# A change to a kernel

A Trainium2 kernel in raw Bass. Each change is traced through the code before it is run; then its result is given, and at the end why.

## The inputs

From the reference program:

~~~python
D_MODEL = 1024
BATCH = 1
SEQ = 512
DEPTH = 2
N_EVEN = (DEPTH + 1) // 2
N_ODD = DEPTH // 2
MIX_WIDTH = D_MODEL
EPS = 1e-6
HG_DIM = 128
HG_WIDTH = MIX_WIDTH // 2
HG_HEADS = HG_WIDTH // HG_DIM
DA_HEAD_DIM = 64
DA_V_DIM = 2 * DA_HEAD_DIM
DA_WIDTH = MIX_WIDTH - HG_WIDTH
DA_HEADS = DA_WIDTH // DA_V_DIM
DA_QK_WIDTH = DA_HEADS * 2 * DA_HEAD_DIM
Q_BLOCK = 128
GLA_HEADS = 4
GLA_DK = MIX_WIDTH // 2 // GLA_HEADS
GLA_DV = MIX_WIDTH // GLA_HEADS
GLA_GATE_RANK = 16
GLA_TAU = 16.0
CHUNK = 64
N_GROUPS = 4
EXPERTS_PER_GROUP = 4
N_EXPERTS = N_GROUPS * EXPERTS_PER_GROUP
TOP_K = 2
D_EXPERT = D_MODEL // 2
EVEN_SIZES = (HG_WIDTH, HG_WIDTH, HG_WIDTH, HG_WIDTH, DA_QK_WIDTH, DA_QK_WIDTH, DA_WIDTH)
EVEN_IN = 3584
ODD_SIZES = (GLA_HEADS * GLA_DK, GLA_HEADS * GLA_DK, GLA_HEADS * GLA_DV, MIX_WIDTH, GLA_GATE_RANK)
ODD_IN = 3088
kernel_name = 'hybrid_hgrn2_diffattn_gla_hmoe'
~~~

The reference program's inputs, by name, type and shape:

~~~text
x: float32 [1, 512, 1024]
attn_norm: float32 [2, 1024]
ffn_norm: float32 [2, 1024]
even_w_in: float32 [1, 1024, 3584]
even_w_out: float32 [1, 1024, 1024]
hg_lb_logits: float32 [1, 512]
hg_o_norm: float32 [1, 128]
da_q_norm: float32 [1, 64]
da_k_norm: float32 [1, 64]
da_lambda: float32 [1, 4, 64]
da_subln: float32 [1, 128]
odd_w_in: float32 [1, 1024, 3088]
gla_w_alpha: float32 [1, 16, 512]
gla_b_alpha: float32 [1, 512]
gla_o_norm: float32 [1, 256]
odd_w_out: float32 [1, 1024, 1024]
moe_w_group: float32 [2, 1024, 4]
moe_b_group: float32 [2, 4]
moe_w_router: float32 [2, 4, 1024, 4]
moe_b_router: float32 [2, 4, 4]
moe_w_gate: float32 [2, 16, 1024, 512]
moe_w_up: float32 [2, 16, 1024, 512]
moe_w_down: float32 [2, 16, 512, 1024]
~~~

## The kernel

This version passes the check below. Parts that the changes do not touch are left out, as marked.

~~~python
from contextlib import ExitStack
import concourse.bass as bass
from concourse import mybir
F32 = mybir.dt.float32
F32R = mybir.dt.float32r
I32 = mybir.dt.int32
U8 = mybir.dt.uint8
ALU = mybir.AluOpType
ACT = mybir.ActivationFunctionType
AX = mybir.AxisListType.X
P = 128
EPS = 1e-6
NEG = -1e30
class PsumBanks:
# ... lines 15 to 17 left out
        self.last = [None] * 8
        self.uses = {}
    def plan(self, key, banks):
        s = banks[0]
        before = sorted({self.last[b] for b in banks if self.last[b] is not None})
        self.count[s] += 1
        self.uses[key] = (s, self.count[s], before)
        for b in banks:
            self.last[b] = (s, self.count[s])
# ... lines 27 to 35 left out
    def acquire_in_loop(self, pe, key, i):
        s, n, _ = self.uses[key]
        pe.wait_ge(self.free[s], i + (n - 1))
    def wait_full(self, eng, key, i=0):
        s, n, _ = self.uses[key]
        eng.wait_ge(self.full[s], i + n)
    def filled(self, key):
        return self.full[self.uses[key][0]]
    def freed(self, key):
        return self.free[self.uses[key][0]]
class Chain:
    def __init__(self, eng, sem):
        self.eng, self.sem, self.n, self.i, self.per = eng, sem, 0, None, 0
# ... lines 49 to 61 left out
def build(nc, t):
    x_in = t["x"]
    B, T, D = x_in.shape
    NT = T // P
# ... lines 66 to 68 left out
    NH = 4
    DK = P
    DVS = (t["hg_o_norm"].shape[1], t["gla_o_norm"].shape[1])
    DA_D = t["da_q_norm"].shape[1]
    RANK = t["gla_w_alpha"].shape[1]
    NG, EPG = t["moe_w_group"].shape[2], t["moe_w_router"].shape[3]
    NE = NG * EPG
    NR = NG + NE
    DE = t["moe_w_gate"].shape[3]
    CAP = 96
    NX = (2 * T - 1) // CAP
    NB = NE + NX
    NBC = 32
    FULLS = T // CAP
    GC = 512
# ... lines 84 to 90 stand in the diff
    ODD = [("q", 0), ("k", 1), ("v", 2), ("v2", 3), ("g", 4), ("g2", 5)]
    MIX = [EVEN, ODD]
# ... lines 93 to 117 stand in the diff
                steps.append(("out", l, i))
            if 0 <= i - 1 < NT:
                steps.append(("oT", l, i - 1))
            if 0 <= i - 2 < NT:
                steps.append(("wo", l, 0, i - 2))
        for i in range(NT + 3):
            if i < NT:
                steps.append(("wo", l, 1, i))
# ... lines 126 to 132 left out
    def norm_steps(n):
        steps = []
# ... lines 135 to 143 left out
    NBK = [NH * dv // GC for dv in DVS]
    ctx = ExitStack()
    with ctx:
        base = nc.sbuf_base
        base += -base % 64
        cursor = [base]
        def at(name, shape, dt, offset):
            return nc.alloc_sbuf_tensor_at(name, shape, dt, offset=offset)
# ... lines 152 to 156 left out
        def sb(name, shape, dt=F32):
            o = cursor[0]
            cursor[0] += size_of(shape, dt)
            return at(name, shape, dt, o)
        def sem(name):
            return ctx.enter_context(nc.semaphore(name))
# ... lines 163 to 165 left out
        etmp = sb("exp_tmp", [P, 2, GC])
        ident = sb("ident", [P, P])
        masks = sb("level_masks", [P, LEVELS + 1, P], U8)
# ... lines 169 to 171 left out
        reset = sb("scan_reset", [P, T], U8)
# ... lines 173 to 177 left out
        lb = sb("lower_bound", [P, 4 * NH])
# ... lines 179 to 182 left out
        lamv = sb("lambda_vecs", [P, 4 * DA_D])
        lam = sb("lambda", [P, 4])
        balpha = sb("b_alpha", [P, NH])
        walpha = sb("w_alpha", [P, NH * DK])
# ... lines 187 to 192 stand in the diff
        el = sb("exp_last", [P, NH, NT])
        mx = sb("score_max", [P, 2, 2])
# ... lines 195 to 198 left out
        arena = cursor[0]
        h = sb("h", [P, NT, D])
        hT = sb("hT", [P, KD, T])
        Q = sb("Q", [P, NH, T])
# ... lines 203 to 209 stand in the diff
        S_at = cursor[0]
        S0 = sb("S0", [P, 2, NH, DVS[0]])
        stag = sb("da_stage", [P, 2, GC])
        assert cursor[0] <= nc.sbuf_usable_end
        dq_at = S_at - 2 * NH * T * 4
# ... lines 215 to 220 stand in the diff
        wgt = at("wgt", [P, 2, T], F32, w_at + 4 * T * 4)
        wgtT = at("wgtT", [P, 2, T], F32, w_at + 6 * T * 4)
        cursor[0] = arena + 2 * NT * D * 4
# ... lines 224 to 239 left out
        for name, shape in dict(
            L=[NT, NR], gmax=[NT], cand=[NT, NG], m=[NT], ohg=[NT, NG], eg=[NT, NG], gsum=[NT], sel=[NT, EPG, NG],
            xl=[NT, EPG], m1=[NT], oh1=[NT, EPG], xl2=[NT, EPG], m2=[NT], oh2=[NT, EPG], e2=[NT], den=[NT],
            wt=[2, NT], OH=[2, NT, NE], M=[NT, NE], R=[NT, NE], N=[NE], nx=[NE], off=[NE], q=[NT, NE], j=[NT, NE],
            b=[NT, NE], tA=[NT, NE], bc=[2, NT], jc=[2, NT], sl=[2, NT], ein=[16, NE], ein2=[16, NE], eidf=[16],
        ).items():
# ... lines 246 to 258 left out
        PS = ctx.enter_context(nc.psum_tensor("PS", [P, 8, GC], F32))
        hbuf = [nc.dram_tensor(f"h_rows{l}", (T, D), F32).ap() for l in range(NL)]
        ybuf = [nc.dram_tensor(f"y_rows{l}", (NB * CAP, D), F32).ap() for l in range(NL)]
        bk = PsumBanks([sem(f"bank{b}_full") for b in range(8)], [sem(f"bank{b}_free") for b in range(8)])
# ... lines 263 to 270 left out
        v_step, a_step = sem("vector_step"), sem("scalar_step")
        sq_done, mean_ready, root_ready = sem("sq_done"), sem("mean_square_ready"), sem("root_ready")
# ... lines 273 to 285 stand in the diff
        lam_s, lam_e = sem("lambda_sums"), sem("lambda_exps")
        h_stored = sem("h_stored")
# ... lines 288 to 298 left out
        ov_gathered = [sem(f"further_gathered{l}") for l in range(NL)]
        ov_pe = [sem(f"further_by_tensor{l}") for l in range(NL)]
# ... lines 301 to 320 stand in the diff
                    reader[first_group[l] + [k for k, _ in MIX[l]].index(s[2])] = s
                    if s[2] not in ("dq", "dk"):
                        qkv_no[s] = len(qkv_no) + 1
# ... lines 324 to 331 stand in the diff
                elif kind == "out":
                    if s[2] < NT - 1:
                        bk.plan(("dS", l, s[2]), [4, 5][:NBK[l]])
                    bk.plan(s, [6, 7][:NBK[l]])
                elif kind == "da":
                    i = s[2]
                    if i < NT * NH:
                        bk.plan(("score", i), [4, 5] if i % 2 == 0 else [2, 3])
# ... lines 340 to 357 left out
        def bank(key):
            return PS[:, bk.uses[key][0], :]
        def expert_loop(eng, body, link=None):
# ... lines 361 to 387 left out
            return SPLITS * ((3 * NE - 2) * l + pos - 2) + part + 1
        def parts(l, p0, par, part):
# ... lines 390 to 395 stand in the diff
            def place_free(n, b=0):
                if n - 3 in reader:
# ... lines 398 to 401 left out
            def cols(w, c):
# ... lines 403 to 407 left out
            for l in range(NL):
# ... lines 409 to 416 left out
                def load(name, e, dst, done):
                    src = t["moe_w_" + name][l, bass.ds(e, 1)].rearrange("a (k p) n -> p (a k) n", p=P)
                    if name == "down":
                        dst = dst.rearrange("p (k c) n -> p k (c n)", c=2)
                    sp.dma_start(dst, src).then_inc(done, 16)
# ... lines 422 to 478 left out
        def _(pool):
            pool.memset(ident[:], 0.0).then_inc(consts, 1)
# ... lines 481 to 510 left out
            roots = [0]
            def power(dst):
                roots[0] += 1
                pool.wait_ge(mean_ready, roots[0])
                pool.tensor_tensor(dst, dst, neghalf[:, 0:dst.shape[-1]], ALU.pow).then_inc(root_ready, 1)
            for l in range(NL):
                for s in STEPS[l]:
# ... lines 518 to 524 stand in the diff
                    for part in range(SPLITS):
                        pool.wait_ge(w_hi, high_count(l, pos, part))
                        w, hi, lo = parts(l, pos, 0, part)
                        pool.tensor_tensor(lo, w, hi.bitcast(F32), ALU.subtract).then_inc(w_lo_first, 1)
# ... lines 529 to 544 left out
                    gather_outputs(l, NE)
        @block.scalar
# ... lines 547 to 560 stand in the diff
                if n:
                    sc.wait_ge(h_ready, NT * n)
                w = t["attn_norm"] if n % 2 == 0 else t["ffn_norm"]
                param(normw[:], w[n // 2:n // 2 + 1, :].broadcast_to([P, D]), nw_loaded)
# ... lines 565 to 572 left out
            def row_stat(n, i):
                if etmp_uses[0]:
                    sc.wait_ge(etmp_free, etmp_uses[0])
                act_(etmp[:].rearrange("p a b -> p (a b)"), x[:, i], ACT.Square,
                     accum_out=xss[:, i:i + 1]).then_inc(sq_done, 1)
                sc.wait_ge(sq_done, NT * n + i + 1)
            def head_norm(key, dv):
# ... lines 580 to 583 left out
                act_(etmp[:, 0:nbk], z, ACT.Square).then_inc(e_ready, 1)
# ... lines 585 to 592 left out
            for l in range(NL):
                for s in STEPS[l]:
                    kind = s[0]
                    if kind == "x":
                        _, n, i = s
# ... lines 598 to 602 left out
                    elif kind in ("hT", "oT"):
# ... lines 604 to 609 left out
                        sc.sem_inc(bk.freed(key), 1)
                        if kind == "hT" and i == NT - 1:
                            if s[1] + 1 < 2 * NL:
                                load_norm(s[1] + 1)
                            if s[1] == 0:
                                sc.wait_ge(lam_s, 1)
                                act_(lam[:, 0:2], lam[:, 2:4], ACT.Exp).then_inc(lam_e, 1)
                                param(balpha[:], t["gla_b_alpha"][0].rearrange("(h p) -> p h", p=P), par2)
                                param(walpha[0:RANK, :], t["gla_w_alpha"][0], par2)
                                param(wa[:], t["odd_w_in"][0][:, NH * 2 * DK + 2 * D:].rearrange(
                                    "(k p) n -> p k n", p=P), par2)
                            if s[1] == 2:
# ... lines 622 to 633 stand in the diff
                        z = bank(s)
                        if what in ("dq", "dk"):
                            take_etmp()
                            act_(etmp[:, 0], z, ACT.Square).then_inc(e_ready, 1)
                        else:
                            if what == "f":
                                link(act_(C[:, u], z, ACT.Sigmoid))
                                link(act_(K[:, u], z, ACT.Sigmoid, scale=-1.0))
                            elif what == "q" and l == 0:
                                link(act_(Q[:, u], z, ACT.Silu))
                            elif what in ("g", "g2"):
                                c0 = GC if what == "g2" else 0
                                link(act_(G[:, u, c0:c0 + GC], z, ACT.Silu))
                            elif what == "v":
                                link(act_(h[:, u, 0:GC], z, ACT.Copy))
# ... lines 649 to 655 stand in the diff
                        what, u = s[2:]
                        bk.wait_full(sc, s)
                        dst, w = (dqT, dqw) if what == "dq" else (dkT, dkw)
                        link(act_(dst[:, :, u * P:(u + 1) * P], bank(s).rearrange("p (h n) -> p h n", h=NH),
# ... lines 660 to 687 stand in the diff
                        head_norm(s, DVS[l])
# ... lines 689 to 692 left out
                    elif kind == "da":
                        i = s[2]
                        j = i - 2
                        if 0 <= j < NT * NH:
# ... lines 697 to 701 left out
                            sc.sem_inc(bk.freed(key), 1)
                        if i < NT * NH:
# ... lines 704 to 708 left out
                            for c in range(2):
                                link(act_(prob[:, i % 2, c, 0:n], PS[:, s0 + c, 0:n], ACT.Exp, scale=DASCALE,
                                          bias=nb[:, i % 2, c:c + 1], accum_out=sm[:, i % 2, c:c + 1]))
                            sc.sem_inc(p_ready, 1)
                            sc.sem_inc(bk.freed(("score", i)), 1)
# ... lines 714 to 716 left out
                def high(p0, b=0, par=0):
                    wait_loaded(sc, l, p0, b, par)
                    for part in range(SPLITS):
                        w, hi, _ = parts(l, p0, par, part)
                        act_(hi, w, ACT.Copy).then_inc(w_hi, 1)
# ... lines 722 to 724 left out
                act_(rt["eg"][:], rt["eg"][:], ACT.Exp).then_inc(r_eg, 1)
                sc.wait_ge(r_x2, l + 1)
                act_(rt["e2"][:], rt["e2"][:], ACT.Exp).then_inc(r_e2, 1)
                def rows_T(b, par):
                    key = ("xgT", l)
                    bk.wait_full(sc, key, b)
                    act_(xgTh[:, par].rearrange("p (g k) n -> p g (k n)", g=2), PS[:, 4:6, 0:4 * CAP], ACT.Copy).then_inc(xgTh_ready, 1)
                def silu(b):
# ... lines 733 to 737 left out
                    sc.sem_inc(bk.freed(("gate", l)), 1)
                def block_act(b, par):
                    is_int = isinstance(b, int)
                    last = is_int and b == NE - 1
# ... lines 742 to 763 left out
                    sc.sem_inc(bk.freed(key), 1)
# ... lines 765 to 774 left out
                with sc.If(more > 0):
                    with sc.Fori(0, NX) as b:
# ... lines 777 to 782 left out
                        act_(ex[0:CAP], PS[0:CAP, 0, :], ACT.Silu).then_inc(ov_act[l], 1)
# ... lines 784 to 795 left out
        def _(pe):
            pe.wait_ge(consts, 11)
            n_st = 0
            for l in range(NL):
# ... lines 800 to 802 left out
                for s in STEPS[l]:
                    kind = s[0]
                    if kind in ("hT", "oT"):
# ... lines 806 to 812 left out
                        for g in range(2):
                            k = (*s, g)
                            bk.acquire(pe, k)
                            for c in range(4):
                                d = (4 * g + c) * P
                                ins = pe.transpose(bank(k)[:, c * P:(c + 1) * P], src[:, i, d:d + P], ident[:])
                            ins.then_inc(bk.filled(k), 1)
                    elif kind == "alpha":
# ... lines 821 to 824 left out
                        bk.acquire(pe, s)
# ... lines 826 to 831 stand in the diff
                            bk.acquire(pe, key)
                            pe.matmul(bank(key), walpha[0:RANK, u * P:(u + 1) * P], aT[0:RANK, :], start=True,
                                      stop=True).then_inc(bk.filled(key), 1)
                    elif kind in ("proj", "half"):
                        _, _, what, u = s
                        s = ("proj", *s[1:])
                        g = n_g + [k for k, _ in MIX[l]].index(what)
# ... lines 839 to 859 left out
                    elif kind == "dT":
                        n_st += 1
                        pe.wait_ge(st_ready, n_st)
                        bk.acquire(pe, s)
                        for c in range(NH):
                            ins = pe.transpose(bank(s)[:, c * P:(c + 1) * P],
# ... lines 866 to 898 stand in the diff
                            key = ("dS", l, i)
                            pe.wait_ge(keT_ready, (NT - 1) * l + i + 1)
# ... lines 901 to 907 stand in the diff
                        o_ = PS[:, 6:6 + NBK[l], :].rearrange("p a b -> p (a b)")
                        if i:
                            pe.wait_ge(S_ready, (NT - 1) * l + i)
                        for c in range(NH):
                            ins = pe.matmul(o_[:, c * dv:(c + 1) * dv], AT[:, i, c], h[:, i, c * dv:(c + 1) * dv],
# ... lines 913 to 917 left out
                    elif kind == "da":
                        i = s[2]
                        if i == 0:
                            pe.wait_ge(daT, 2 * NT)
                            pe.wait_ge(QKV_a, qkv_no[("proj", 0, "dv", 3)])
# ... lines 923 to 955 left out
                    elif kind == "wo":
                        _, _, c, i = s
# ... lines 958 to 994 left out
                for k in range(2 * NT):
# ... lines 996 to 998 left out
                    ins.then_inc(bk.filled(key) if k == 2 * NT - 1 else idx_step, 1)
# ... lines 1000 to 1037 left out
                def block_pe(b, par):
                    is_int = isinstance(b, int)
                    last = is_int and b == NE - 1
# ... lines 1041 to 1069 left out
                pe.wait_ge(bk.freed(("down", l)), bk.uses[("down", l)][1] + NE - 1)
# ... lines 1071 to 1097 left out
        @block.vector
        def _(ve):
# ... lines 1100 to 1106 stand in the diff
            def rsqrt(dst, sums, n):
                roots[0] += 1
                ts(dst, sums, 1.0 / n, EPS, ALU.mult, ALU.add).then_inc(mean_ready, 1)
                ve.wait_ge(root_ready, roots[0])
            def head_norm(key, dv, outer, dst):
                z = PS[:, bk.uses[key][0]:bk.uses[key][0] + NH * dv // GC, :].rearrange("p a b -> p (a b)")
# ... lines 1113 to 1115 left out
                ve.sem_inc(etmp_free, 1)
# ... lines 1117 to 1122 left out
                ve.sem_inc(bk.freed(key), 1)
            def constants():
                link(ve.memset(AT[:], 0.0))
                link(ve.memset(reset[:], 1.0))
                link(ve.memset(reset[:].rearrange("p (i j) -> p i j", j=P)[:, :, 0], 0.0))
                ve.wait_ge(par1, 16 * 8)
                link(tt(lb[:, NH:2 * NH], lb[:, 0:NH], lb[:, 0:NH], ALU.subtract))
                link(ts(lb[:, NH:2 * NH], lb[:, NH:2 * NH], 1.0, None, ALU.add))
                link(ve.reciprocal(lbt[:, 0], lb[:, NH:2 * NH]))
# ... lines 1132 to 1138 stand in the diff
                    ins = red(lam[:, 2 + c:3 + c], v[:, 2 * c], AX, ALU.add)
                    if c == 0:
# ... lines 1141 to 1143 left out
                link(ts(subw[:], subw[:], 1.0 - LAM0, None, ALU.mult))
                ve.wait_ge(consts, 11)
                link(tt(xx[:], ii[:], jj[:], ALU.bitwise_xor))
                link(tt(m1_[:], ii[:], jj[:], ALU.is_gt))
                for s in range(LEVELS):
# ... lines 1149 to 1156 stand in the diff
                    if kind == "h":
                        _, n, i = s
# ... lines 1159 to 1162 left out
                        ve.wait_ge(sq_done, NT * n + i + 1)
                        rsqrt(xrs[:, i:i + 1], xss[:, i:i + 1], D)
                        stt(h[:, i], x[:, i], xrs[:, i:i + 1], normw[:], ALU.mult, ALU.mult).then_inc(h_ready, 1)
# ... lines 1166 to 1174 left out
                    elif kind in ("hT", "oT"):
# ... lines 1176 to 1180 left out
                        ve.sem_inc(bk.freed(key), 1)
                        if s == ("hT", 0, NT - 1):
                            constants()
                    elif kind == "alpha":
                        link(ve.memset(AT[:], 0.0))
                        ve.wait_ge(par2, 16 * 4)
                        bk.wait_full(ve, s)
# ... lines 1188 to 1206 stand in the diff
                        if what in ("g", "g2"):
                            ve.wait_ge(QKV_a, qkv_no[s])
                            c0 = GC if what == "g2" else 0
                            dv = DVS[l]
                            gd = G[:, u, c0:c0 + GC].rearrange("p (h n) -> p h n", n=dv)
                            link(tt(gd, gd, onw[:, 0:dv].unsqueeze(1).broadcast_to([P, GC // dv, dv]), ALU.mult))
# ... lines 1213 to 1276 stand in the diff
                        if i < NT - 1:
                            key = ("dS", l, i)
# ... lines 1279 to 1281 left out
                            ds_ = PS[:, 4:4 + NBK[l], :].rearrange("p a b -> p (a b)")
# ... lines 1283 to 1291 left out
                            ve.sem_inc(bk.freed(key), 1)
                        head_norm(s, dv, lambda c: G[:, i, c * dv:(c + 1) * dv], G[:, i, 0:NH * dv])
                    elif kind == "da":
# ... lines 1295 to 1299 left out
                        if i < NT * NH:
# ... lines 1301 to 1307 left out
                            ts(nb[:, i % 2], mx[:, i % 2], -DASCALE, None, ALU.mult).then_inc(nb_ready, 1)
                        i -= 1
                        if 0 <= i < NT * NH:
# ... lines 1311 to 1313 left out
                            else:
                                bk.wait_full(ve, ("inter", 0, NT - 2))
# ... lines 1316 to 1319 left out
                            stt(wgt[:, i % 2, 0:n], prob[:, i % 2, 1, 0:n], rs[:, i % 2, 1:2], wgt[:, i % 2, 0:n],
                                ALU.mult, ALU.add).then_inc(wgt_ready, 1)
# ... lines 1322 to 1325 left out
                    elif kind == "wo":
                        _, _, c, i = s
# ... lines 1328 to 1330 left out
                        ve.sem_inc(bk.freed(s), 1)
# ... lines 1332 to 1338 left out
                ve.sem_inc(bk.freed(key), 1)
# ... lines 1340 to 1382 left out
                ve.sem_inc(bk.freed(key), 1)
# ... lines 1384 to 1404 left out
                for c in range(2):
                    for i in range(NT):
                        k = c * NT + i
                        if k >= 2:
                            ve.wait_ge(idx_step, (2 * NT - 1) * l + k - 1)
# ... lines 1410 to 1417 left out
                ve.sem_inc(bk.freed(key), 1)
# ... lines 1419 to 1429 left out
                def low(p0, b=0, par=0):
                    for part in range(SPLITS):
                        w, hi, lo = parts(l, p0, par, part)
                        ve.wait_ge(w_hi, b * (3 * SPLITS) + high_count(l, p0, part))
                        tt(lo, w, hi.bitcast(F32), ALU.subtract).then_inc(w_lo, 1)
                def rows_T(b, par):
# ... lines 1436 to 1442 left out
                    ve.sem_inc(bk.freed(key), 1)
                def times_up(b):
                    ve.wait_ge(ex_ready, b + (l * NE + 1))
                    if l or not isinstance(b, int) or b:
                        s_, n_, _ = bk.uses[("actT", l)]
# ... lines 1448 to 1451 left out
                    ve.sem_inc(bk.freed(("up", l)), 1)
                def block_ve(b, par):
                    is_int = isinstance(b, int)
                    last = is_int and b == NE - 1
# ... lines 1456 to 1464 left out
                    ve.sem_inc(bk.freed(key), 1)
# ... lines 1466 to 1483 left out
            for i in range(NT):
                for c in range(2):
# ... lines 1486 to 1489 left out
                    stt(x[:, i], yg[:, k % 4], rt["wt"][:, c, i:i + 1], x[:, i], ALU.mult, ALU.add).then_inc(x_new, 1)
# ... lines 1491 to 1508 left out
~~~

## The check

Each version is built for the chip and then run in the instruction-level simulator with its race detector on. The run must end, and the outputs must be finite and agree with the reference within bounds. A version can fail by a data race, a semaphore race, a deadlock, NaN or inf, wrong values, a read of memory that it has not written, or a refusal by the build. The simulator fills memory that was never written with NaN and refuses most reads of bytes that still belong to an earlier tile.

## Change 1, to the kernel above

~~~diff
--- before.py
+++ after.py
@@ -84,7 +84,7 @@
     LAM0 = 0.2
     QSCALE = float(DK) ** -0.5
     DASCALE = float(DA_D) ** -0.5
-    GATE_SCALE = (1.0, 1.0 / 16.0)
+    GATE_SCALE = 1.0 / 16.0
     LEVELS = 7
     assert (B, NT, KD, NL, HW, DE, NH * DVS[1]) == (1, 4, 8, 2, 512, 512, D) and NB <= NBC
     EVEN = [("f", 1), ("q", 0), ("dq", 4), ("dk", 5), ("dv", 6), ("v", 2), ("g", 3)]
@@ -93,25 +93,27 @@
     first_group = [0, len(EVEN) + 2]
     def mixer_steps(l):
         units = [("proj", l, k, u) for k, _ in MIX[l] for u in range(4)]
-        levels = [[("cum", l), ("prep", l, 0)]]
-        for s in range(1, LEVELS):
-            levels.append([("prep", l, s), ("mm", l, s - 1), ("put", l, s - 1)])
-        levels.append([("mm", l, LEVELS - 1), ("put", l, LEVELS - 1)])
-        levels.append([("mm", l, LEVELS), ("put", l, LEVELS), ("inter", l)])
+        levels = []
+        for e in range(LEVELS + 1):
+            for p in range(2):
+                levels.append(([("put", l, e - 1, p), ("upd", l, e, p)] if e else []) + [("mm", l, e, p)])
+        last = [("put", l, LEVELS, p) for p in range(2)] + [("upd", l, LEVELS + 1, p) for p in range(2)]
         da = [("da", l, i) for i in range(NT * NH + 3)] if l == 0 else []
-        steps = ([("alpha", l)] if l == 1 else []) + units[:4 * 2]
-        late = None
+        steps = units[:8] if l == 0 else units[:4] + [("alpha", l)] + units[4:6] + [("alpha2", l)] + units[6:8]
+        steps.append(("cum", l))
+        late = []
         for n, unit in enumerate(units[8:]):
-            if l == 0 and n >= 12:
-                steps += [("half", *unit[1:]), da[2 * (n - 12)]]
-            steps.append(unit)
-            if late:
-                steps.append(late)
-            late = ("dT", *unit[1:]) if unit[2] in ("dq", "dk") else None
-            if n < len(levels):
-                steps += levels[n]
-            if l == 0 and n >= 12:
-                steps.append(da[2 * (n - 12) + 1])
+            if n < 8:
+                steps += levels[2 * n] + [("half", *unit[1:])] + late + levels[2 * n + 1] + [unit]
+            elif l == 0 and n >= 12:
+                steps += [("half", *unit[1:]), da[2 * (n - 12)], unit, da[2 * (n - 12) + 1]]
+            else:
+                steps += [unit] + late
+            if n == 8:
+                steps += last
+            if n == 9:
+                steps.append(("inter", l))
+            late = [("stage", *unit[1:]), ("dT", *unit[1:])] if unit[2] in ("dq", "dk") else []
         steps += da[16:]
         for i in range(NT + 2):
             if i < NT:
@@ -187,6 +189,8 @@
         wa = sb("w_a", [P, KD, RANK])
         ss = sb("sum_sq", [P, 8])
         rstd = sb("rstd", [P, 8])
+        dsum = sb("da_sum_sq", [P, 2, 8])
+        dstd = sb("da_rstd", [P, 2, 8])
         xss = sb("x_sum_sq", [P, NT])
         xrs = sb("x_rstd", [P, NT])
         neghalf = sb("minus_half", [P, 8])
@@ -203,7 +207,8 @@
         K = sb("K", [P, NH, T])
         C = sb("C", [P, NH, T])
         G = sb("G", [P, NT, D])
-        W = sb("W", [P, 2, NH * T])
+        w_first = cursor[0]
+        cursor[0] += 2 * NH * T * 4
         AT = sb("AT", [P, NT, NH, P])
         dqT = sb("dqT", [P, NH, T])
         dkT = sb("dkT", [P, NH, T])
@@ -215,6 +220,10 @@
         S1 = at("S1", [P, 2, NH, DVS[1]], F32, dq_at)
         aT = at("aT", [P, T], F32, dq_at + 2 * NH * DVS[1] * 4)
         S = [S0, S1]
+        decays = [C[:]] + [at(f"decay{n}", [P, NH, T >> n], F32, w_first + 4 * NH * (T - (T >> (n - 1))))
+                           for n in range(1, LEVELS)] + [el[:]]
+        keT = at("keT", [P, NT - 1, NH * P], F32, w_first + 4 * NH * T)
+        zab = at("log_sigmoid_in", [P, 2, NH * T], F32, w_first)
         QE = Q[:].rearrange("p h n -> p (h n)")
         w_at = dq_at - NT * NH * P * 4 - 2 * NH * T * 4
         prob = at("prob", [P, 2, 2, T], F32, w_at)
@@ -273,13 +282,11 @@
         h_ready, hT_a, hT_v = sem("h_ready"), sem("hT_by_scalar"), sem("hT_by_vector")
         x_new = sem("x_updated")
         e_ready, etmp_free = sem("exp_ready"), sem("exp_tmp_free")
-        sig_ready = sem("sigmoid_ready")
-        C_ready = sem("log_decay_ready")
         QKV_a, QKV_v = sem("heads_by_scalar"), sem("heads_by_vector")
         st_ready, daT = sem("da_staged"), sem("daT_ready")
         aT_ready = sem("aT_ready")
-        D_ready, E_ready, X_ready = sem("diff_ready"), sem("decay_ready"), sem("scaled_ready")
-        mm_done, put_done = sem("level_scored"), sem("level_put")
+        X_ready, put_done = sem("scaled_ready"), sem("level_put")
+        f_ready, z_ready, ln_ready = sem("decays_ready"), sem("gate_in_ready"), sem("softplus_ready")
         keT_ready, S_ready = sem("keT_ready"), sem("state_ready")
         o_done = sem("o_done")
         nb_ready, p_ready, wgt_ready, wT_ready = sem("bias_ready"), sem("prob_ready"), sem("wgt_ready"), sem("wgtT_ready")
@@ -301,20 +308,22 @@
         ov_act = [sem(f"further_by_scalar{l}") for l in range(NL)]
         ov_ve = [sem(f"further_by_vector{l}") for l in range(NL)]
         ov_y = [sem(f"further_outputs{l}") for l in range(NL)]
-        lb_ready = sem("lower_bound_ready")
         ov_stored = [sem(f"further_stored{l}") for l in range(NL)]
-        idx_step, v_half = sem("idx_step"), sem("vector_half")
+        idx_step = sem("idx_step")
         gather_issued, group_taken = sem("gather_issued"), sem("group_taken")
+        def stage_root(what, u):
+            return NT + (NT if what == "dk" else 0) + u + 1
         reader, qkv_no, tr_no = {}, {}, {}
         for l in range(NL):
             for s in STEPS[l]:
                 kind = s[0]
                 if kind == "alpha":
                     bk.plan(s, [4])
+                elif kind == "alpha2":
                     for u in range(4):
-                        bk.plan((*s, u), [u])
+                        bk.plan((*s, u), [4 + u])
                 elif kind == "half":
-                    bk.plan(("proj", *s[1:]), [s[3] % 2])
+                    bk.plan(("proj", *s[1:]), [s[3] % 2 if s[2] in ("v", "g") and l == 0 else s[3]])
                 elif kind == "proj":
                     if s not in bk.uses:
                         bk.plan(s, [s[3]])
@@ -324,8 +333,8 @@
                 elif kind == "dT":
                     bk.plan(s, [s[3]])
                 elif kind == "mm":
-                    for i in range(NT):
-                        bk.plan((*s, i), [4 + i])
+                    for c in (2 * s[3], 2 * s[3] + 1):
+                        bk.plan((*s, c), [4 + c])
                 elif kind == "inter":
                     for i in range(NT - 1):
                         bk.plan((*s, i), [4 + i])
@@ -390,6 +399,8 @@
             j = place(l, p0, par)
             r = slice(part * KS, (part + 1) * KS)
             return ew[j][:, r], whi[:, (p0 + par) % 2, r], ew_lo[j][:, r]
+        def scaled_count(l, e, p):
+            return (2 * LEVELS + 3) * l + (2 * e + p if e else 1)
         block = ctx.enter_context(nc.Block())
         @block.sync
         def _(sp):
@@ -518,7 +529,7 @@
                     if s[0] == "h":
                         power(xrs[:, s[2]:s[2] + 1])
                     elif s[0] == "proj" and s[2] in ("dq", "dk"):
-                        power(rstd[:])
+                        power(dstd[:, s[3] % 2])
                     elif s[0] == "out" or s[0] == "da" and s[2] >= 3 and (s[2] - 3) % NH == NH - 1:
                         power(rstd[:, 0:NH])
                 for pos in range(2):
@@ -547,14 +558,11 @@
         def _(sc):
             link = Chain(sc, a_step)
             act_ = sc.activation
-            etmp_uses, e_uses, sig_uses = [0], [0], [0]
+            etmp_uses = [0]
             def take_etmp():
                 if etmp_uses[0]:
                     sc.wait_ge(etmp_free, etmp_uses[0])
                 etmp_uses[0] += 1
-            def wait_sums():
-                sig_uses[0] += 1
-                sc.wait_ge(sig_ready, sig_uses[0])
             def param(dst, src, s):
                 sc.dma_start(dst, src, allow_slow_non_contiguous=True).then_inc(s, 16)
             def load_norm(n):
@@ -622,12 +630,13 @@
                                 param(onw[:], t["gla_o_norm"].broadcast_to([P, DVS[1]]), par2)
                             if s[1] % 2 == 0:
                                 load_router(l)
-                    elif kind == "alpha":
-                        for u in range(4):
-                            wait_sums()
-                            link(act_(etmp[:, 1], etmp[:, 1], ACT.Exp, scale=-1.0))
-                            act_(etmp[:, 1], etmp[:, 1], ACT.Ln, bias=1.0).then_inc(e_ready, 1)
-                            etmp_uses[0] += 1
+                    elif kind == "alpha2":
+                        sc.wait_ge(z_ready, NH)
+                        link(act_(zab[:, 1], zab[:, 1], ACT.Exp, scale=-1.0))
+                        act_(zab[:, 1], zab[:, 1], ACT.Ln, bias=1.0).then_inc(ln_ready, 1)
+                    elif kind == "cum" and l == 1:
+                        sc.wait_ge(ln_ready, 2)
+                        act_(C[:], C[:], ACT.Exp, scale=GATE_SCALE).then_inc(f_ready, 1)
                     elif kind == "proj":
                         _, _, what, u = s
                         bk.wait_full(sc, s)
@@ -649,7 +658,8 @@
                             elif what in ("v2", "dv"):
                                 link(act_(h[:, u, GC:D], z, ACT.Copy))
                             else:
-                                link(act_((Q if what == "q" else K)[:, u], z, ACT.Copy))
+                                dst, scale = (Q, 1.0) if what == "q" else (K, QSCALE)
+                                link(act_(dst[:, u], z, ACT.Copy, scale=scale))
                             sc.sem_inc(QKV_a, 1)
                             sc.sem_inc(bk.freed(s), 1)
                     elif kind == "dT":
@@ -660,28 +670,11 @@
                              ACT.Copy, scale=w[:, 0:1]))
                         sc.sem_inc(daT, 1)
                         sc.sem_inc(bk.freed(s), 1)
-                    elif kind == "cum":
-                        if l == 0:
-                            sc.wait_ge(lb_ready, 1)
-                            for u in range(NH):
-                                link(act_(C[:, u], C[:, u], ACT.Ln, scale=lb[:, 2 * NH + u:2 * NH + u + 1],
-                                          bias=lb[:, NH + u:NH + u + 1]))
-                                sc.sem_inc(C_ready, 1)
-                    elif kind == "prep":
-                        sc.wait_ge(D_ready, (LEVELS + 1) * l + s[2] + 1)
-                        buf = W[:, s[2] % 2]
-                        act_(buf, buf, ACT.Exp, scale=GATE_SCALE[l]).then_inc(E_ready, 1)
                     elif kind == "inter":
-                        sc.wait_ge(D_ready, (LEVELS + 1) * (l + 1))
-                        act_(W[:, 1], W[:, 1], ACT.Exp, scale=GATE_SCALE[l]).then_inc(E_ready, 1)
-                        c_last = C[:].rearrange("p h (i j) -> p h i j", j=P)[:, :, :, P - 1]
-                        link(act_(el[:], c_last, ACT.Exp, scale=GATE_SCALE[l]))
-                        act_(W[:, 0], C[:].rearrange("p h n -> p (h n)"), ACT.Exp,
-                             scale=GATE_SCALE[l]).then_inc(E_ready, 1)
                         for i in range(NT - 1):
                             key = (*s, i)
                             bk.wait_full(sc, key)
-                            link(act_(K[:, i], bank(key), ACT.Copy))
+                            link(act_(keT[:, i], bank(key), ACT.Copy))
                             sc.sem_inc(keT_ready, 1)
                             sc.sem_inc(bk.freed(key), 1)
                     elif kind == "out":
@@ -826,6 +819,7 @@
                         for k in range(KD):
                             ins = pe.matmul(bank(s)[0:RANK, :], wa[:, k, :], hT[:, k, :], start=k == 0, stop=k == KD - 1)
                         ins.then_inc(bk.filled(s), 1)
+                    elif kind == "alpha2":
                         pe.wait_ge(aT_ready, 1)
                         for u in range(4):
                             key = (*s, u)
@@ -866,33 +860,29 @@
                                                stag[:, s[3] % 2, c * P:(c + 1) * P], ident[:])
                         ins.then_inc(bk.filled(s), 1)
                     elif kind == "mm":
-                        lev = s[2]
-                        if lev < LEVELS:
-                            pe.wait_ge(X_ready, (LEVELS + 2) * l + lev + 1)
-                        for i in range(NT):
-                            key = (*s, i)
+                        _, _, e, p = s
+                        pe.wait_ge(X_ready, scaled_count(l, e, p))
+                        for c in (2 * p, 2 * p + 1):
+                            key = (*s, c)
                             bk.acquire(pe, key)
-                            for c in range(NH):
-                                if lev < LEVELS:
-                                    a = b = W[:, lev % 2, c * T + i * P:c * T + (i + 1) * P]
-                                else:
-                                    a, b = K[:, c, i * P:(i + 1) * P], Q[:, c, i * P:(i + 1) * P]
-                                ins = pe.matmul(bank(key)[:, c * P:(c + 1) * P], a, b, start=True, stop=True)
+                            for i in range(NT):
+                                cols = slice(i * P, (i + 1) * P)
+                                ins = pe.matmul(bank(key)[:, cols], K[:, c, cols], Q[:, c, cols], start=True, stop=True)
                             ins.then_inc(bk.filled(key), 1)
                     elif kind == "inter":
-                        pe.wait_ge(X_ready, (LEVELS + 2) * l + LEVELS + 1)
+                        pe.wait_ge(X_ready, scaled_count(l, LEVELS + 1, 1))
                         for i in range(NT - 1):
                             key = (*s, i)
                             bk.acquire(pe, key)
                             for c in range(NH):
                                 ins = pe.transpose(bank(key)[:, c * P:(c + 1) * P],
-                                                   W[:, 1, c * T + i * P:c * T + (i + 1) * P], ident[:])
+                                                   K[:, c, i * P:(i + 1) * P], ident[:])
                             ins.then_inc(bk.filled(key), 1)
                     elif kind == "out":
                         i = s[2]
                         dv = DVS[l]
                         if i == 0:
-                            pe.wait_ge(X_ready, (LEVELS + 2) * l + LEVELS + 2)
+                            pe.wait_ge(X_ready, scaled_count(l, LEVELS + 1, 1))
                             pe.wait_ge(QKV_a, max(v for k, v in qkv_no.items() if k[1] == l and k[2] in ("v", "v2")))
                             pe.wait_ge(put_done, 4 * (LEVELS + 1) * (l + 1))
                         if i < NT - 1:
@@ -901,7 +891,7 @@
                             bk.acquire(pe, key)
                             ds_ = PS[:, 4:4 + NBK[l], :].rearrange("p a b -> p (a b)")
                             for c in range(NH):
-                                ins = pe.matmul(ds_[:, c * dv:(c + 1) * dv], K[:, i, c * P:(c + 1) * P],
+                                ins = pe.matmul(ds_[:, c * dv:(c + 1) * dv], keT[:, i, c * P:(c + 1) * P],
                                                 h[:, i, c * dv:(c + 1) * dv], start=True, stop=True)
                             ins.then_inc(bk.filled(key), 1)
                         bk.acquire(pe, s)
@@ -1100,7 +1090,7 @@
             link = Chain(ve, v_step)
             tt, ts, stt, cp = ve.tensor_tensor, ve.tensor_scalar, ve.scalar_tensor_tensor, ve.tensor_copy
             red = ve.tensor_reduce
-            e_uses, halves, n_st, roots = [0], [0], [0], [0]
+            e_uses, n_st, roots = [0], [0], [0]
             def wait_e():
                 e_uses[0] += 1
                 ve.wait_ge(e_ready, e_uses[0])
@@ -1132,7 +1122,7 @@
                 link(tt(lbt[:, 1], lb[:, NH:2 * NH], lbt[:, 0], ALU.mult))
                 link(tt(lb[:, NH:2 * NH], lbt[:, 1], lbt[:, 1], ALU.subtract))
                 link(ts(lb[:, 2 * NH:3 * NH], lb[:, NH:2 * NH], -1.0, 1.0, ALU.mult, ALU.add))
-                ve.sem_inc(lb_ready, 1)
+                link(ts(lb[:, 3 * NH:4 * NH], lb[:, 2 * NH:3 * NH], QSCALE, None, ALU.mult))
                 for c in range(2):
                     v = lamv[:].rearrange("p (a n) -> p a n", a=4)
                     link(tt(v[:, 2 * c], v[:, 2 * c], v[:, 2 * c + 1], ALU.mult))
@@ -1149,8 +1139,6 @@
                     link(stt(m2_[:], xx[:], float(1 << s), m1_[:], ALU.is_ge, ALU.mult))
                     link(stt(masks[:, s], xx[:], float(2 << s), m2_[:], ALU.is_lt, ALU.mult))
                 link(tt(masks[:, LEVELS], ii[:], jj[:], ALU.is_equal))
-            Cf = C[:].rearrange("p h n -> p (h n)")
-            Qf, Kf = Q[:].rearrange("p h n -> p (h n)"), K[:].rearrange("p h n -> p (h n)")
             for l in range(NL):
                 for s in STEPS[l]:
                     kind = s[0]
@@ -1188,19 +1176,17 @@
                         link(cp(aT[0:RANK, :], bank(s)[0:RANK, :]))
                         ve.sem_inc(aT_ready, 1)
                         ve.sem_inc(bk.freed(s), 1)
+                    elif kind == "alpha2":
                         for u in range(4):
                             key = (*s, u)
                             bk.wait_full(ve, key)
-                            b_ = balpha[:, u:u + 1]
-                            if u == 0:
-                                ve.wait_ge(sq_done, NT * (2 * l + 1))
-                            link(ts(etmp[:, 0], bank(key), b_, None, ALU.add))
-                            link(stt(etmp[:, 1], etmp[:, 0], -1.0, etmp[:, 0], ALU.mult, ALU.max))
+                            zu, zm = (zab[:, c, u * T:(u + 1) * T] for c in range(2))
+                            link(ts(zu, bank(key), balpha[:, u:u + 1], None, ALU.add))
                             ve.sem_inc(bk.freed(key), 1)
-                            ve.sem_inc(sig_ready, 1)
-                            wait_e()
-                            link(stt(C[:, u], etmp[:, 0], 0.0, etmp[:, 1], ALU.min, ALU.subtract))
-                            ve.sem_inc(etmp_free, 1)
+                            stt(zm, zu, -1.0, zu, ALU.mult, ALU.max).then_inc(z_ready, 1)
+                        ve.wait_ge(ln_ready, 1)
+                        stt(C[:].rearrange("p h n -> p (h n)"), zab[:, 0], 0.0, zab[:, 1], ALU.min, ALU.subtract
+                            ).then_inc(ln_ready, 1)
                     elif kind == "proj":
                         _, _, what, u = s
                         z = bank(s)
@@ -1213,64 +1199,60 @@
                         elif what in ("dq", "dk"):
                             wait_e()
                             e0 = etmp[:, 0]
-                            link(red(ss[:], e0.rearrange("p (g n) -> p g n", n=DA_D), AX, ALU.add))
+                            link(red(dsum[:, u % 2], e0.rearrange("p (g n) -> p g n", n=DA_D), AX, ALU.add))
                             ve.sem_inc(etmp_free, 1)
-                            rsqrt(rstd[:], ss[:], DA_D)
-                            n_st[0] += 1
-                            if n_st[0] > 2:
-                                prev = ("dT", 0, "dq" if n_st[0] - 3 < NT else "dk", (n_st[0] - 3) % NT)
-                                bk.wait_full(ve, prev)
-                            link(tt(stag[:, u % 2].rearrange("p (g n) -> p g n", n=DA_D),
-                                    z.rearrange("p (g n) -> p g n", n=DA_D),
-                                    rstd[:].unsqueeze(2).broadcast_to([P, 8, DA_D]), ALU.mult))
-                            ve.sem_inc(st_ready, 1)
-                            ve.sem_inc(bk.freed(s), 1)
+                            roots[0] += 1
+                            ts(dstd[:, u % 2], dsum[:, u % 2], 1.0 / DA_D, EPS, ALU.mult, ALU.add).then_inc(mean_ready, 1)
+                    elif kind == "stage":
+                        _, _, what, u = s
+                        key = ("proj", *s[1:])
+                        n_st[0] += 1
+                        ve.wait_ge(root_ready, stage_root(what, u))
+                        if n_st[0] > 2:
+                            prev = ("dT", 0, "dq" if n_st[0] - 3 < NT else "dk", (n_st[0] - 3) % NT)
+                            bk.wait_full(ve, prev)
+                        link(tt(stag[:, u % 2].rearrange("p (g n) -> p g n", n=DA_D),
+                                bank(key).rearrange("p (g n) -> p g n", n=DA_D),
+                                dstd[:, u % 2].unsqueeze(2).broadcast_to([P, 8, DA_D]), ALU.mult))
+                        ve.sem_inc(st_ready, 1)
+                        ve.sem_inc(bk.freed(key), 1)
                     elif kind == "cum":
                         ve.wait_ge(QKV_a, qkv_no[("proj", l, MIX[l][1][0], NH - 1)])
                         ve.wait_ge(QKV_a, qkv_no[("proj", l, MIX[l][0][0], NH - 1)])
-                        link(ts(Qf, Qf, QSCALE, None, ALU.mult))
                         if l == 0:
-                            link(tt(K[:], K[:], lb[:, 2 * NH:3 * NH].unsqueeze(2).broadcast_to([P, NH, T]), ALU.mult))
-                            ve.wait_ge(C_ready, NH)
-                        for c in range(NH):
-                            ins = ve.tensor_tensor_scan(C[:, c], reset[:], C[:, c], 0.0, ALU.mult, ALU.add)
-                        link(ins)
-                    elif kind == "prep":
-                        lev = s[2]
-                        half = 1 << lev
-                        buf = W[:, lev % 2].rearrange("p (m c j) -> p m c j", c=2, j=half)
-                        Cv = Cf.rearrange("p (m c j) -> p m c j", c=2, j=half)
-                        mid = Cv[:, :, 0, half - 1:half].broadcast_to([P, NH * T // (2 * half), half])
-                        if lev >= 2:
-                            for i in range(NT):
-                                bk.wait_full(ve, ("mm", l, lev - 2, i))
-                        tt(buf[:, :, 0], mid, Cv[:, :, 0], ALU.subtract).then_inc(v_half, 1)
-                        halves[0] += 1
-                        tt(buf[:, :, 1], Cv[:, :, 1], mid, ALU.subtract).then_inc(D_ready, 1)
-                        ve.wait_ge(v_half, halves[0])
-                        ve.wait_ge(E_ready, (LEVELS + 2) * l + lev + 1)
-                        Kv = Kf.rearrange("p (m c j) -> p m c j", c=2, j=half)
-                        Qv = Qf.rearrange("p (m c j) -> p m c j", c=2, j=half)
-                        tt(buf[:, :, 0], buf[:, :, 0], Kv[:, :, 0], ALU.mult)
-                        link(tt(buf[:, :, 1], buf[:, :, 1], Qv[:, :, 1], ALU.mult))
+                            for c in range(NH):
+                                ts(K[:, c], K[:, c], lb[:, 3 * NH + c:3 * NH + c + 1], None, ALU.mult)
+                            for c in range(NH):
+                                ins = ts(C[:, c], C[:, c], lb[:, 2 * NH + c:2 * NH + c + 1], lb[:, NH + c:NH + c + 1],
+                                         ALU.mult, ALU.add)
+                            link(ins)
                         ve.sem_inc(X_ready, 1)
+                        if l == 1:
+                            ve.wait_ge(f_ready, 1)
+                    elif kind == "upd":
+                        _, _, e, p = s
+                        for c in (2 * p, 2 * p + 1):
+                            bk.wait_full(ve, ("mm", l, e - 1, p, c))
+                        hs = slice(2 * p, 2 * p + 2)
+                        if e == 1:
+                            tt(Q[:, hs], Q[:, hs], C[:, hs], ALU.mult).then_inc(X_ready, 1)
+                        else:
+                            half = 1 << (e - 2)
+                            Qv, Kv = (a[:, hs].rearrange("p h (m c j) -> p (h m) c j", c=2, j=half) for a in (Q, K))
+                            G_s = decays[e - 2][:, hs].rearrange("p h (m c) -> p (h m) c", c=2)
+                            shape = [P, NH * T // (4 * half), half]
+                            tt(Qv[:, :, 1], Qv[:, :, 1], G_s[:, :, 0:1].broadcast_to(shape), ALU.mult)
+                            tt(Kv[:, :, 0], Kv[:, :, 0], G_s[:, :, 1:2].broadcast_to(shape), ALU.mult).then_inc(X_ready, 1)
+                            link(tt(decays[e - 1][:, hs].rearrange("p h m -> p (h m)"), G_s[:, :, 0], G_s[:, :, 1], ALU.mult))
                     elif kind == "put":
-                        for i in range(NT):
-                            key = ("mm", *s[1:], i)
+                        _, _, e, p = s
+                        for c in (2 * p, 2 * p + 1):
+                            key = ("mm", *s[1:], c)
                             bk.wait_full(ve, key)
-                            m = masks[:, s[2]].unsqueeze(1).broadcast_to([P, NH, P])
-                            link(ve.copy_predicated(AT[:, i], m, bank(key).rearrange("p (h n) -> p h n", h=NH)))
+                            m = masks[:, e - 1 if e else LEVELS].unsqueeze(1).broadcast_to([P, NT, P])
+                            link(ve.copy_predicated(AT[:, :, c], m, bank(key).rearrange("p (i n) -> p i n", i=NT)))
                             ve.sem_inc(bk.freed(key), 1)
                             ve.sem_inc(put_done, 1)
-                    elif kind == "inter":
-                        n = (LEVELS + 2) * l + LEVELS
-                        Cv = C[:].rearrange("p h (i j) -> p (h i) j", j=P)
-                        last = Cv[:, :, P - 1:P].broadcast_to([P, NH * NT, P])
-                        tt(W[:, 1].rearrange("p (m j) -> p m j", j=P), last, Cv, ALU.subtract).then_inc(D_ready, 1)
-                        ve.wait_ge(E_ready, n + 1)
-                        tt(W[:, 1], W[:, 1], Kf, ALU.mult).then_inc(X_ready, 1)
-                        ve.wait_ge(E_ready, n + 2)
-                        tt(QE, W[:, 0], Qf, ALU.mult).then_inc(X_ready, 1)
                     elif kind == "out":
                         i = s[2]
                         dv = DVS[l]
~~~

### Trace

1. Hunks in order.
- `GATE_SCALE` becomes the scalar 1/16.
- `mixer_steps`: steps `upd`, `alpha2` and `stage` appear, `prep` goes; `mm` and `put` gain a head-pair index p; `half` is used for n < 8.
- Buffers `dsum` and `dstd` are added.
- Tile `W` is replaced by reserved bytes at `w_first`; `decays`, `keT` and `zab` are placed in them.
- Semaphores: `f_ready`, `z_ready` and `ln_ready` are new; the D, E, sigmoid, C, lb, `mm_done` and `v_half` ones go.
- Plans: `alpha2` takes banks 4..7, `half` takes s[3] outside l=0 v/g, and `mm` takes bank 4+c per head. `stage_root` and `scaled_count` are added.
- Pool: the dq/dk power acts on `dstd`.
- Scalar: alpha is batched, K takes QSCALE on its copy in layer 1, `inter` writes `keT`.
- Tensor: `mm` reads K and Q directly, `inter` transposes K, `out` reads `keT`.
- Vector: `lb` gets a fourth group, `cum` has no scan, `upd` and `stage` are added, `put` works per head.

2. Does the algebra still give the decayed scores? With e=1, Q_t is multiplied by f_t, and mask 0 picks pairs (t odd, t-1): Q_t f_t K_(t-1), correct. With e=2, half=1: Q_3 *= f_2, K_0 *= f_1, and `decays[1]` = f_0 f_1. The pair (3,0) gets f_1 f_2 f_3, correct. With e=8, half=64, `decays[7]` is `el`, the product over 128 positions. Q then holds the prefix decay and K the suffix decay, as `inter` and `out` need. The recurrence holds.

3. Shapes for e=8: a pair of heads gives (h m)=2*4=8, c=2, j=64. `shape` is [P, 4*512/(4*64)=8, 64]. `decays[6]` is [P,4,8], so `G_s` is [P,8,2]; the output `el[:, hs]` flattens to 8. For e=2, `shape` is [P,512,1] and `G_s` [P,512,2]. All agree.

4. X_ready: layer 0 gets 1 from `cum` and 16 from `upd` e=1..8 with p=0,1, making 17. `scaled_count(0,0,p)`=1, (0,1,0)=2, (0,4,1)=9, (0,8,1)=17. Layer 1 starts at 17, and (1,0,p)=18 follows its `cum`. 2*7+3=17 agrees.

5. Could `upd` rewrite Q or K while TensorE reads them? Each `upd` first does `bk.wait_full(ve, ("mm", l, e - 1, p, c))` for both heads of the pair, and those matmuls read only that pair. At e=1, the Q multiply has no link; e=2 waits for matmuls that waited on its X_ready increment. For e>=2 the closing `link(tt(decays...))` follows both multiplies on a queue which the Trainium skill calls strict FIFO. No hazard appears here.

6. Banks 4..7: `mm` e takes one bank per head, and the matching `put` frees it before the next `mm` of that pair. `last` puts p=0 and p=1 before `inter`, which takes 4..6. `alpha` and `alpha2` precede the first layer-1 `mm`. For dq/dk, proj u holds bank u until `stage` frees it, then `dT` takes it in that order on all streams. No cycle is visible.

7. Is the `dstd` root count right? Four h roots come first, so dq u uses 4+u+1 and dk u uses 8+u+1; `stage_root` gives exactly these. `stage(u)` comes ahead of the next dq/dk proj in the step list, so two slots suffice.

8. Layer-1 gates: z_ready reaches 4 before ACT reads `zab[:, 1]`; ACT's Ln sets ln_ready to 1, the vector subtraction sets it to 2, and ACT's Exp on C waits for 2. f_ready then releases `cum`. The value is exp((min(z,0)-ln(1+exp(-|z|)))/16), correct. Each waited value is met by one chain of increments.

9. Bytes at `w_first`. `decays[1]` is at +0 with 4096 bytes, `decays[2]` at +4096, `decays[3]` at +6144, and the rest end below +8192. `keT` is at +4*NH*T = +8192, with 3*512*4 = 6144 bytes, ending at +14336. `zab` takes all 16384. Within the new names nothing collides while live.

10. Do older names occupy those bytes? After the reserved 16384 come `AT` (4*4*128*4 = 8192), `dqT` (8192) and `dkT` (8192), then `S_at`. So `dq_at = S_at - 2 * NH * T * 4` is the start of dqT, and `w_at = dq_at - NT * NH * P * 4 - 2 * NH * T * 4` is dqT-8192-16384 = `w_first`. Hence `prob` is +0..+8192, `wgt` at `w_at + 4 * T * 4` is +8192..+12288, and `wgtT` is +12288..+16384. `keT[0]` and `keT[1]` lie exactly under `wgt`, and `keT[2]` under the first part of `wgtT`.

11. Are they live together? In layer 0, `inter` is appended at n == 9, where ACT does `link(act_(keT[:, i], bank(key), ACT.Copy))`. The `da` steps begin at n = 12 and finish with `steps += da[16:]`; only then come the `out` steps. In `da`, the vector engine does `stt(wgt[:, i % 2, 0:n], ..., wgt[:, i % 2, 0:n], ALU.mult, ALU.add)` for all 16 units, covering both slots at all query blocks up to n. At `out` 0, TensorE runs `ds_` from `keT[:, i, c * P:(c + 1) * P]`. The removed line kept the transposes in `K[:, i]`, outside this region. So the state matmuls read attention weights in place of decayed keys.

12. Is it a race instead? ACT's keT copies precede its exp of `da` 0 on its chain, and the vector write to `wgt` consumes those exps, signalled by `p_ready`. So the overwrite follows the keT write. TensorE consumes `wgt` under the `wgt_ready` handshake before `out`, whose `keT_ready` wait is long since met. The writer of `wgtT` is in lines left out, so its ordering is not shown; the printed `wgt` overlap is ordered. The `("inter", 0, NT - 2)` wait waits for the TensorE transposes and does not preserve `keT`.

13. Is the damage finite? The bytes hold finite softmax weights or differences, so dS for i=0,1 is finite and wrong, and the state for blocks 1..3 of layer 0 is wrong. `head_norm` rescales o but cannot restore its direction. Layer 1 has no `da`, so its `keT` survives.

14. Ranking: the overlap of `keT` with `wgt` happens on every schedule. The counts, shapes and banks traced close. The forecast is a run that ends, with finite outputs that differ from the reference. A race report through the unseen `wgtT` lines is a lesser possibility.

Verdict before the run: it gives wrong values (chance of passing: 4 in 100).

### Result

The version read memory that it had not written, or went out of bounds.

~~~text
RuntimeError: Attempt to read data for sbuf tensor keT_105 (id: 62) accessed memory that's potentially conflicting with
  - wgt_108 (line 153, 
~~~

## Trying a fix

Steps 10 and 11 found this. The message, cut after "(line 153,", names `keT_105`, id 62, as the tile read and `wgt_108` as the conflicting one. The repair needs 6144 bytes free from `inter` to `out`; `C` offers 8192, dead after `upd` e=2 until layer 1's `alpha2`.

~~~diff
--- before.py
+++ after.py
@@ -223,5 +223,5 @@
         decays = [C[:]] + [at(f"decay{n}", [P, NH, T >> n], F32, w_first + 4 * NH * (T - (T >> (n - 1))))
                            for n in range(1, LEVELS)] + [el[:]]
-        keT = at("keT", [P, NT - 1, NH * P], F32, w_first + 4 * NH * T)
+        keT = C
         zab = at("log_sigmoid_in", [P, 2, NH * T], F32, w_first)
         QE = Q[:].rearrange("p h n -> p (h n)")
~~~

Each `C[:, i]` holds 512 values, as a transposed block needs, and lies outside the attention tiles. The tensor engine waits for the last `X_ready` before transposing, so every read of `C` by `upd` precedes the scalar copies. Layer 1 rewrites all of `C` in `alpha2`, after the layer 0 state matmuls. A left-out alias of `C`, or a fault in the reordered steps that this one hid, remains the risk. Chance of passing: 82 in 100.

The patched version passed the check.

The run confirms that `C` holds the transposes intact from `inter` to `out` in both layers in the simulator; the patched version was not run on a chip. The patch cures the fault: the decayed keys now survive the attention steps. It adds no wait and keeps the rest of the change. What it gives up is only a separate tile for `keT`, so `C` serves two uses in turn. The printed lines show no second place to mend.

## Why change 1 failed

The rule that decides the case is in the check: most reads are refused when the bytes belong to another tile. The only printed reader of `keT` is the `ds_` matmul, so it is likely the refused one, first at i = 0.

Before the change, the transposes went into `K[:, i]`, which lies outside the region of the attention tiles.

By the code's order, a chip would multiply attention weights in place of decayed keys and give wrong layer-0 states (not run).

The trace in hindsight. Steps 9 to 11 reached the cause, with the right bytes and the right lifetimes. Step 13 went wrong: "The bytes hold finite softmax weights or differences, so dS for i=0,1 is finite and wrong". It assumed without checking that, in the simulator, the read would go through and only the comparison would object. The statement of the check says that the simulator "refuses most reads of bytes that still belong to an earlier tile". The refusal comes before any value is compared. Step 14 carried the same mistake into its forecast of a run that ends with finite, different outputs.

Step 5 also leaned on FIFO. The Trainium skill's VectorE page warns that queue order alone does not make a same-engine read-after-write safe. The code of step 5 stands unchanged in the patched version, and the message does not concern it.

To carry over. When a change moves a buffer into hand-placed shared bytes, compute every alias's range and compare lifetimes, from each write to the last read that needs it. If another name writes the bytes in between, this checker refuses most such reads before wrong values can appear.
